# A change to a kernel

A Trainium2 kernel in Tile. Each change is traced through the code before it is run; then its result is given, and at the end why.

## The inputs

From the reference program:

~~~python
D_MODEL = 1024
BATCH = 1
SEQ = 1024
DEPTH = 1
D_MIX = D_MODEL
D_A = D_MIX // 2
D_B = D_MIX - D_A
HEAD_DIM = 64
N_GROUPS_A = D_A // HEAD_DIM
N_GROUPS_B = D_B // HEAD_DIM
K_SHORT = 3
K_CONFORMER = 31
K_FFN = 3
D_FF = 2816
D_IN = 3 * D_A + 2 * D_B
RMS_EPS = 1e-6
LN_EPS = 1e-5
kernel_name = "hybrid_shortconv_conformer_convffn_block"
_drawn_inputs = setup_inputs
def setup_inputs(seed: int = 0) -> dict:
    key = jax.random.key(seed)
    ks = jax.random.split(key, 16)
    f32 = jnp.float32
    def nrm(k, shape, scale):
        return jax.random.normal(k, shape, f32) * scale
    return {
        "x": jax.random.normal(ks[0], (BATCH, SEQ, D_MODEL), f32),
        "norm_mix_g": 1.0 + nrm(ks[1], (DEPTH, D_MODEL), 0.05),
        "w_in": nrm(ks[2], (DEPTH, D_MODEL, D_IN), D_MODEL ** -0.5),
        "conv_a_w": nrm(ks[3], (DEPTH, K_SHORT, D_A), K_SHORT ** -0.5),
        "conv_b_w": nrm(ks[4], (DEPTH, K_CONFORMER, D_B), K_CONFORMER ** -0.5),
        "conv_b_b": nrm(ks[5], (DEPTH, D_B), 0.02),
        "ln_b_g": 1.0 + nrm(ks[6], (DEPTH, D_B), 0.05),
        "ln_b_b": nrm(ks[7], (DEPTH, D_B), 0.02),
        "w_out": nrm(ks[8], (DEPTH, D_MIX, D_MODEL), D_MIX ** -0.5),
        "norm_ffn_g": 1.0 + nrm(ks[9], (DEPTH, D_MODEL), 0.05),
        "w_gate": nrm(ks[10], (DEPTH, D_MODEL, D_FF), D_MODEL ** -0.5),
        "w_up": nrm(ks[11], (DEPTH, D_MODEL, D_FF), D_MODEL ** -0.5),
        "conv_ffn_w": nrm(ks[12], (DEPTH, K_FFN, D_FF), K_FFN ** -0.5),
        "w_down": nrm(ks[13], (DEPTH, D_FF, D_MODEL), D_FF ** -0.5),
        "norm_final_g": 1.0 + nrm(ks[14], (D_MODEL,), 0.05),
    }
def setup_inputs(seed=0):
    import zlib
    import numpy as np
    out = dict(_drawn_inputs(seed))
    spreads = {}
    factors = {'conv_b_b': 4.19, 'ln_b_b': 7.642}
    for name, (base, spread) in spreads.items():
        noise = np.random.default_rng([zlib.crc32(name.encode()), seed]).standard_normal(out[name].shape)
        drawn = base * np.exp(spread * noise) if base else spread * noise
        out[name] = __import__('jax').numpy.asarray(drawn.astype(out[name].dtype))
    for name, factor in factors.items():
        out[name] = (out[name] * factor).astype(out[name].dtype)
    return out
~~~

## The kernel

This version passes the check below. Parts that the changes do not touch are left out, as marked.

~~~python
from contextlib import ExitStack
import concourse.bass as bass
import concourse.tile as tile
from concourse import mybir
from concourse._compat import with_exitstack
F32 = mybir.dt.float32
F32R = mybir.dt.float32r
AF = mybir.ActivationFunctionType
ALU = mybir.AluOpType
PSUM = bass.MemoryType.PSUM
P = 128
S = 1024
H = 512
D = 1024
KD = D // P
D_A = 512
NJ = D_A // P
NCT = 2560 // P
NF = 2816 // P
KC = 31
RMS_EPS = 1e-6
LN_EPS = 1e-5
NCH, PPC = 3, 3
NTAIL = NF - 2 * NCH * PPC
NHEAD = 2
UPAD = 16
PIECES = [(0, 192), (192, 384), (384, 512)]
OPS = ("B11", "B21", "T1", "T2", "T4", "T3", "B22")
WB, TB, NWU = 4, 5, 8
UW = S + 2 * UPAD
G_MIX, G_FFN, G_FIN = 0, 8, 16
W_A = 24
W_B = W_A + 3 * NJ
B_B = W_B + KC * NJ
LN_G = B_B + NJ
LN_B = LN_G + NJ
W_F = LN_B + NJ
NCONST = W_F + 3 * NF
@with_exitstack
def block_kernel(ctx: ExitStack, tc, xT, win01, win, wout, wgate, wup, wdown, consts, outT):
    nc = tc.nc
    def open_pool(name, bufs, side="left", **kw):
        return tc.alloc_tile_pool(name=name, bufs=bufs, side=side, reuse_waits="tile", **kw)
    cpool = open_pool("const", 1)
    apool = open_pool("arena", 1)
    wraw = open_pool("wraw", 2)
    wspl = open_pool("wspl", WB)
    dpool = tc.alloc_tile_pool(name="dram", bufs=1, space=bass.MemoryType.DRAM)
    ps = open_pool("ps", 6, space=PSUM)
    psm = open_pool("psm", 2, space=PSUM)
    ucp = open_pool("uc", 1, side="right")
    rrp = open_pool("rr", 1, side="right")
    tmp = open_pool("tmp", TB)
    accp = open_pool("accp", 1)
    stp = open_pool("stp", 1)
    cst = cpool.tile([P, NCONST], F32, name="cst")
    ones = cpool.tile([P, P], F32, name="ones")
    ones_r = cpool.tile([P, P], F32R, name="ones_r")
    eps_r = cpool.tile([P, 1], F32, name="eps_r")
    eps_l = cpool.tile([P, 1], F32, name="eps_l")
    R = [apool.tile([P, 8, H], F32R, name=f"r{i}") for i in range(6)]
    u = ucp.tile([P, NJ * UW], F32, name="u")
    c = ucp.tile([P, NJ * S], F32, name="c")
    rr = rrp.tile([P, 2 * S], F32, name="rr")
    h1 = [(R[0], R[1]), (R[2], R[3])]
# ... lines 66 to 70 left out
    xr = ub[:2] + cb + ub[2:]
    r1, rsq = rr[:, :S], rr[:, S:]
    r2 = r1
    def f32(ap):
        return ap.bitcast(F32)
    def pool(out, a, b, op):
        nc.gpsimd.tensor_tensor(out=out, in0=a, in1=b, op=op)
    def minus(eng, out, a, b):
        eng.tensor_tensor(out=out, in0=a, in1=b, op=ALU.subtract)
    def col(i):
        return cst[:, i : i + 1]
    def half(ap, h):
        return ap[h] if isinstance(ap, list) else ap[:, h * H : h * H + H]
    def scratch(name):
        return tmp.tile([P, S], F32, tag="t", name=name)
    def psum():
        return [ps.tile([P, H], F32, tag="mm", name="mm") for _ in range(2)]
    def urgent():
        return tc.high_priority(offset=3000)
# ... lines 90 to 94 left out
    N_IN = len(order)
    order += 2 * [("out", dt) for dt in range(KD)]
    N_OUT = len(order)
    def w_src(key):
        return (win if key[0] == "in" else wout)[key[1]]
    def hilo():
        return [wspl.tile([P, D], F32R, tag=t, name=t) for t in ("whi", "wlo")]
    def load_raw(p, tag, src, n=D):
        t = p.tile([P, n], F32, tag=tag, name=tag)
        nc.sync.dma_start(t, src)
        return t
    def split(y, hi, lo, lo_eng):
        nc.scalar.activation(hi, y, AF.Copy)
        minus(lo_eng, lo, y, f32(hi))
    prepped = {}
    def prep(idx):
        raw = load_raw(wraw, "raw", w_src(order[idx]))
        hi, lo = hilo()
        split(raw, hi, lo, nc.gpsimd if idx >= 6 else nc.vector)
        prepped[idx] = tuple(t.rearrange("p (k m) -> p k m", m=P) for t in (hi, lo))
    nprep = [0]
    def get(idx, ahead=2):
        while nprep[0] <= min(idx + ahead, len(order) - 1):
            prep(nprep[0])
            nprep[0] += 1
        return prepped[idx]
    def mm3(out, whi, wlo, hi, lo, first, last):
        nc.tensor.matmul(out, whi, hi, start=first, stop=False)
        nc.tensor.matmul(out, whi, lo, start=False, stop=False)
        nc.tensor.matmul(out, wlo, hi, start=False, stop=last)
    def mm_half(pt, w, acts, h):
        for k in range(KD):
            mm3(half(pt, h), w[0][:, k, :], w[1][:, k, :], *acts(h, k), k == 0, k == KD - 1)
    def mm_both(outs, ws, acts, hook=None):
        n = len(ws)
        for k, (wh, wl) in enumerate(ws):
# ... lines 131 to 134 left out
            if hook:
                hook(k)
    def mm_tile(idx, acts, hook=None):
        whi, wlo = get(idx)
        pt = psum()
        mm_both(pt, [(whi[:, k, :], wlo[:, k, :]) for k in range(KD)], acts, hook)
        return pt
    def total_parts(a, eng):
        st = stp.tile([P, S], F32R, tag="st", name="st")
        hi, lo = st[:, :H], st[:, H:]
        nc.scalar.activation(hi, a, AF.Copy)
        minus(eng, lo, a, f32(hi))
        return hi, lo
    def total_of(hi, lo):
        m = psm.tile([P, H], F32, tag="sm", name="total")
        nc.tensor.matmul(m, ones_r, hi, start=True, stop=False)
        nc.tensor.matmul(m, ones_r, lo, start=False, stop=True)
        return m
    def total(a, eng):
        return total_of(*total_parts(a, eng))
    def rstd(m, std, out, eps, n):
        nc.scalar.activation(std, m, AF.Sqrt, bias=eps, scale=1.0 / n)
        nc.vector.reciprocal(out, std)
    def a1(h, k):
        return h1[h][0][:, k, :], h1[h][1][:, k, :]
    nc.vector.memset(eps_r, RMS_EPS)
    nc.vector.memset(eps_l, LN_EPS)
    nc.vector.memset(ones, 1.0)
    nc.vector.memset(ones_r.bitcast(F32), 1.0)
    nc.vector.memset(R[5][:, 0, :].bitcast(F32), 1.0)
    wu = psm.tile([P, H], F32, tag="sm", name="wu")
    for _ in range(NWU):
        nc.tensor.matmul(wu, ones_r, R[5][:, 0, :], start=True, stop=True)
    warm = cpool.tile([P, 1], F32, name="warm")
    nc.scalar.activation(warm, eps_r, AF.Sqrt)
    def load_h1(h, k):
        hi, lo = h1[h]
        x = xs[h][:, k, :]
        nc.scalar.activation(hi[:, k, :], x, AF.Copy, scale=col(G_MIX + k))
        nc.vector.scalar_tensor_tensor(lo[:, k, :], x, col(G_MIX + k), f32(hi[:, k, :]), ALU.mult, ALU.subtract)
    acc1 = [accp.tile([P, H], F32, tag=f"acc{h}", name=f"acc1{h}") for h in range(2)]
# ... lines 176 to 186 left out
        std = scratch("std")[:, :H]
# ... lines 188 to 190 left out
    for i in range(2):
        w01.append([wspl.tile([P, D], F32R, tag=t, name=f"{t}{i}").rearrange("p (k m) -> p k m", m=P) for t in ("whi", "wlo")])
    nprep[0] = 2
    raw01 = rr.rearrange("p (k i m) -> p k i m", i=2, m=P)
    def load_w01(a, b):
        nc.scalar.dma_start(raw01[:, a:b], win01[:, a:b])
    def split_w01(a, b):
        for i, (hi, lo) in enumerate(w01):
            nc.vector.tensor_copy(hi[:, a:b, :], raw01[:, a:b, i, :])
            minus(nc.vector, lo[:, a:b, :], raw01[:, a:b, i, :], f32(hi[:, a:b, :]))
# ... lines 201 to 213 left out
    with tc.manual_schedule(engines={nc.tensor.engine}):
# ... lines 215 to 228 left out
        def late_stat(k):
            if k == 5:
                with urgent():
                    stat_h1(1)
        pg1 = mm_tile(2, a1, late_stat)
    def uj(j, a, n):
        return u[:, j * UW + a : j * UW + a + n]
    def b_tile(j, pg, pv):
        t = scratch(f"g{j}")
        with urgent():
            for h in range(2):
                g, r = half(t, h), half(r1, h)
                nc.vector.tensor_tensor(out=g, in0=pg[h], in1=r, op=ALU.mult)
                nc.scalar.activation(g, g, AF.Sigmoid)
                pool(g, g, r, ALU.mult)
                nc.vector.tensor_tensor(out=uj(j, UPAD + h * H, H), in0=pv[h], in1=g, op=ALU.mult)
    for j in range(NJ):
        nc.gpsimd.memset(uj(j, 0, UPAD), 0.0)
        nc.gpsimd.memset(uj(j, UPAD + S, UPAD), 0.0)
    def conv_b(j, h, dve=True):
        fin = half(cb[j], h)
        acc = psm.tile([P, H], F32, tag="sm", name="cv") if dve else fin
        for k in range(KC):
            src = uj(j, UPAD + h * H + k - KC // 2, H)
            w = col(W_B + j * KC + k)
            if k == 0:
                nc.scalar.activation(acc, src, AF.Identity, scale=w, bias=col(B_B + j))
            elif not dve:
                t = accp.tile([P, H], F32, tag=f"acc{k % 2}", name="tap")
                nc.scalar.activation(t, src, AF.Copy, scale=w)
                pool(acc, acc, t, ALU.add)
            else:
                nc.vector.scalar_tensor_tensor(fin if k == KC - 1 else acc, src, w, acc, ALU.mult, ALU.add)
            yield
# ... lines 263 to 268 left out
    def late():
        return tc.high_priority(offset=-LATE)
    LATE = 1200
# ... lines 272 to 310 left out
        s, std = half(ub[2 * h], 0), half(ub[2 * h], 1)
# ... lines 312 to 326 left out
    def y_of(h, k):
        t, j = (yA, k) if k < NJ else (yB, k - NJ)
        return t[h][:, j, :], t[h][:, NJ + j, :]
    def out_mm(pt, e, w, h, ks):
        for k in ks:
            mm3(half(pt, e), w[0][:, k, :], w[1][:, k, :], *y_of(h, k), k == 0, k == KD - 1)
    x2d = dpool.tile([KD, P, S], F32, name="x2d")
    yd = {o: dpool.tile([P, NCH * PPC, H], F32, name=f"yd{o}") for o in OPS}
    ytail = dpool.tile([NTAIL, P, S], F32, name="ytail")
    def out_done(pt, dt, h, acc):
        x = half(xr[dt], h)
        with urgent():
# ... lines 339 to 349 left out
    xop = {"B11": R[2], "B21": R[3], "T1": R[0], "T4": R[4], "T3": R[1], "B22": R[5]}
    def blk(d, h):
        return half(xr[d], h)
    def norm_x(h, ds):
        for d in ds:
            nc.vector.scalar_tensor_tensor(blk(d, h), blk(d, h), col(G_FFN + d), half(r2, h), ALU.mult, ALU.mult)
    def to_op(o, d0, h):
        for i in range(4):
            split(blk(d0 + i, h), xop[o][:, i, :], xop[o][:, 4 + i, :], nc.vector)
    def diff(d0, d1, dst, eng):
        for i in range(4):
            (da, ha), (db, hb), (dd, hd) = d0, d1, dst
            eng.tensor_tensor(out=blk(dd + i, hd), in0=blk(da + i, ha), in1=blk(db + i, hb), op=ALU.subtract)
    def stat_r2(h, acc):
        std = scratch("std")[:, :H]
        rstd(total(acc, nc.vector), std, half(r2, h), eps_r, D)
    HEAD = 4
    accs2 = [accp.tile([P, H], F32, tag=f"acc{h}", name=f"acc2{h}") for h in range(2)]
    for h in range(2):
        pts, ws = {}, {}
        def start(dt):
            ws[dt] = get(N_IN + 8 * h + dt, 0 if h == 0 and dt < HEAD else 2)
            if dt % 2 == 0:
                pts[dt // 2] = psum()
# ... lines 374 to 392 left out
    def g_job(f):
        raw = load_raw(wraw, "raw", wgate[f])
        hl = hilo()
        split(raw, *hl, nc.vector)
        return raw, hl
    def w_split(src, hl):
        split(load_raw(wraw, "raw", src), *hl, nc.vector)
        return hl
# ... lines 401 to 403 left out
    g2 = g_job(2)
    def parts(hl, a, n):
        return [t[:, a : a + n * P].rearrange("p (k m) -> p k m", m=P) for t in hl]
    def g_parts(hl, n):
        return {"A11": parts(hl, 0, n), "A12": parts(hl, n * P, n)}
    class Sums:
        def __init__(self, n, eng=None):
            self.n, self.w, self.eng = n, n * P, eng or nc.gpsimd
        def sum_of(self, a, b, op):
            t = wsum.tile([P, H], F32, tag="s", name="s")[:, : self.w]
            self.eng.tensor_tensor(out=t, in0=a, in1=b, op=op)
            return t
        def first(self, g, v):
            w, h12 = self.w, hilo()
            s1 = self.sum_of(v[:, :w], v[:, w : 2 * w], ALU.add)
            self.s2 = self.sum_of(s1, g[:, :w], ALU.subtract)
            for i, s in enumerate((s1, self.s2)):
                split(s, *[t[:, i * w : i * w + w] for t in h12], nc.vector)
            return {"S1": parts(h12, 0, self.n), "S2": parts(h12, w, self.n)}
        def second(self, g, v, pool22=None, h34=None):
            w = self.w
            h22 = [pool22.tile([P, H], F32R, tag=t, name=t) for t in ("ahi", "alo")] if pool22 else hilo()
            split(v[:, w : 2 * w], *[t[:, :w] for t in h22], nc.vector)
            h34 = h34 or hilo()
            s4 = self.s2
            self.eng.tensor_tensor(out=s4, in0=g[:, w : 2 * w], in1=s4, op=ALU.subtract)
            s3 = self.sum_of(g[:, :w], v[:, :w], ALU.subtract)
            for i, s in enumerate((s3, s4)):
                split(s, *[t[:, i * w : i * w + w] for t in h34], nc.vector)
            return {"A22": parts(h22, 0, self.n), "S3": parts(h34, 0, self.n), "S4": parts(h34, w, self.n)}
    def bank(name):
        return ps.tile([P, H], F32, tag="mm", name=name)
    def bank2(name):
        return psm.tile([P, H], F32, tag="sm", name=name)
    def copy_of(b, name):
        t = cpy.tile([P, H], F32, tag="c", name=name)
        nc.scalar.activation(t, b, AF.Copy)
        return t
    class Pair:
        def __init__(self, n, x):
            self.n, self.x, self.w = n, x, {}
        def mul(self, out, s, o, first=True):
            w, n = self.w[s], self.n
            for k in range(n):
                x = self.x(o, k)
                for wz, xz in ((0, 0), (0, 1), (1, 0)):
                    nc.tensor.matmul(
                        out, w[wz][:, k, :], x[xz], start=first and k + wz + xz == 0,
                        stop=k == n - 1 and wz == 1, skip_group_check=not first)
        def m1(self, copy=True):
            self.a = bank("a")
            self.mul(self.a, "A11", "B11")
            if copy:
                with urgent():
                    self.after1()
        def m2(self):
            self.b = bank2("b")
            self.mul(self.b, "A12", "B21")
            with urgent():
                self.after2()
        def m5(self):
            self.c = bank("c")
            self.mul(self.c, "S1", "T1")
            with urgent():
                self.after5()
        def m6(self):
            self.mul(self.a, "S2", "T2", False)
            with urgent():
                self.after6()
        def m4(self):
            self.d = bank2("d")
            self.mul(self.d, "A22", "T4")
            with urgent():
                self.after4()
        def m7(self):
            self.mul(self.a, "S3", "T3", False)
            with urgent():
                self.after7()
        def m3(self):
            self.mul(self.c, "S4", "B22", False)
            with urgent():
                self.after3()
            self.done()
    ys = {}
    def tt():
        return tp.tile([P, S], F32, tag="t", name="t")
    def ff_done(f, g, v):
        cc = tt()
        w = W_F + 3 * f
        nc.scalar.activation(cc, g, AF.Copy, scale=col(w + 1))
# ... lines 494 to 500 left out
        ys[f] = cc
        if f % 2 == 0:
            return
        ye, yo, t12, t34 = ys.pop(f - 1), ys.pop(f), tt(), tt()
        pool(half(t12, 0), half(ye, 1), half(ye, 0), ALU.subtract)
        pool(half(t12, 1), half(yo, 1), half(t12, 0), ALU.subtract)
        pool(half(t34, 0), half(yo, 1), half(ye, 1), ALU.subtract)
        pool(half(t34, 1), half(t12, 1), half(yo, 0), ALU.subtract)
        for o, t, h in (("B11", ye, 0), ("B21", yo, 0), ("T1", t12, 0), ("T2", t12, 1), ("T3", t34, 0), ("T4", t34, 1), ("B22", yo, 1)):
            nc.sync.dma_start(yd[o][:, f // 2, :], half(t, h))
    class Ffn(Pair):
        def __init__(self, f):
            super().__init__(4, lambda o, k: (xop[o][:, k, :], xop[o][:, 4 + k, :]))
            self.f, self.g, self.v = f, None, None
        def add(self, out, a, b, op=ALU.add):
            nc.vector.tensor_tensor(out=out, in0=a, in1=b, op=op)
        def after1(self):
            self.a0 = copy_of(self.a, "a0")
        def after2(self):
            self.g = tt()
            self.add(half(self.g, 0), self.a0, self.b)
        def after5(self):
            pass
        def after6(self):
            self.a1 = copy_of(self.a, "a1")
        def after4(self):
            pass
        def after7(self):
            a2 = copy_of(self.a, "a2")
            self.v = tt()
            self.add(half(self.v, 1), a2, self.c)
            self.add(half(self.v, 0), a2, self.d, ALU.subtract)
        def after3(self):
            self.add(half(self.g, 1), self.a1, self.c)
        def done(self):
            ff_done(self.f, self.g, self.v)
    class FirstHeld(Ffn):
        def after2(self):
            self.add(self.a0, self.a0, self.b)
        def after5(self):
            self.g = tt()
            nc.scalar.activation(half(self.g, 0), self.a0, AF.Copy)
    class Plain:
        def __init__(self, f):
            self.f = f
            self.w = [g_parts(hl, 4) for hl in cw[f]]
        def mul(self, out, e, s, x, first):
            for k in range(4):
                hi, lo = x[:, k, :], x[:, 4 + k, :]
                w = self.w[e][s]
                for wz, xz in ((0, hi), (0, lo), (1, hi)):
                    nc.tensor.matmul(
                        out, w[wz][:, k, :], xz, start=first and k == 0 and wz == 0 and xz is hi,
                        stop=not first and k == 3 and wz == 1)
        def first(self):
            self.held = []
            for e in range(2):
                b = bank("a")
                self.mul(b, e, "A11", xop["B11"], True)
                self.mul(b, e, "A12", xop["B21"], False)
                self.held.append(copy_of(b, "a0"))
        def second_a(self):
            self.c = [bank("c") for _ in range(2)]
            for e in range(2):
                self.mul(self.c[e], e, "A11", xop["B12"], True)
        def second_b(self):
            for e in range(2):
                self.mul(self.c[e], e, "A12", xop["B22"], False)
        def finish(self):
            out = []
            for e in range(2):
                t = tt()
                nc.scalar.activation(half(t, 0), self.held[e], AF.Copy)
                nc.scalar.activation(half(t, 1), self.c[e], AF.Copy)
                out.append(t)
            ff_done(self.f, *out)
    fp = [FirstHeld(f) if f == NHEAD else Ffn(f) for f in range(NF)]
    plain = [Plain(f) for f in range(NHEAD)]
    def raw_u(f):
        return load_raw(rup, "up", wup[f])
    def ff_prep(f):
        raw, hl = g_job(f)
        fp[f].w.update(g_parts(hl, 4))
        up, s = raw_u(f), Sums(4)
        fp[f].w.update(s.first(raw, up))
        fp[f].w.update(s.second(raw, up, a22p))
    V = nc.vector
    p2 = fp[NHEAD]
    p2.w.update(g_parts(g2[1], 4))
    with tc.manual_schedule(engines={nc.tensor.engine, V.engine}):
        with urgent():
            hl = total_parts(accs2[1], V)
        b = bank("a")
        plain[0].mul(b, 0, "A11", xop["B11"], True)
        with urgent():
            std = scratch("std")[:, :H]
            rstd(total_of(*hl), std, half(r2, 1), eps_r, D)
            norm_x(1, range(4))
        for p in (stp, accp, tmp):
            p.release()
        wsum = open_pool("wsum", 3)
        rup = open_pool("rup", 1)
        cpy = open_pool("cpy", 5)
        plain[0].mul(b, 0, "A12", xop["B21"], False)
        plain[0].held = [copy_of(b, "a0")]
        b = bank("a")
        plain[0].mul(b, 1, "A11", xop["B11"], True)
        plain[0].mul(b, 1, "A12", xop["B21"], False)
        plain[0].held.append(copy_of(b, "a0"))
        with urgent():
            norm_x(1, range(4, KD))
        rrp.release()
        xo6 = open_pool("xo6", 1)
        xop["T2"] = xop["B12"] = xo6.tile([P, 8, H], F32R, name="xt2")
        with urgent():
# ... lines 616 to 619 left out
        up2, s2 = raw_u(NHEAD), Sums(4, V)
        p2.w.update(s2.first(g2[0], up2))
        with urgent():
            diff((0, 1), (0, 0), (0, 0), V)
            to_op("T1", 0, 0)
        p2.m2()
        plain[0].second_a()
        plain[0].second_b()
        with urgent():
            diff((4, 1), (0, 0), (0, 0), V)
            diff((0, 0), (4, 0), (4, 0), V)
            diff((4, 1), (0, 1), (0, 1), V)
            to_op("T3", 0, 1)
            to_op("T4", 4, 0)
        plain[1].second_a()
        with urgent():
            to_op("T2", 0, 0)
        p2.w.update(s2.second(g2[0], up2))
        plain[1].second_b()
    ucp.release()
    a22p = open_pool("a22", 2, side="right")
    tp = open_pool("t", 6, side="right")
    with tc.manual_schedule(engines={nc.tensor.engine}):
        for p in plain:
            p.finish()
        for f in range(NHEAD, NF):
            p = fp[f]
            if f + 1 < NF:
                ff_prep(f + 1)
            if f > NHEAD:
                p.m1()
                fp[f - 1].m3()
                p.m2()
            p.m5()
            p.m6()
            p.m4()
            p.m7()
        fp[-1].m3()
    xo6.release()
    tp.release()
    xrp = open_pool("xr", 1, side="right")
    xd = [xrp.tile([P, 2, S], F32, name=f"xd{i}") for i in (3, 2, 1, 0)][::-1]
    rup2 = open_pool("rup2", 1)
    ysp = open_pool("ys", 2)
    W3 = PPC * P
    rblocks = [R[i][:, j, :] for i in (2, 3, 0, 4, 1, 5) for j in range(8)]
    def xblock(o, k, z):
        return rblocks[OPS.index(o) * 2 * PPC + z * PPC + k]
    def stage(src):
        t = ysp.tile([P, H], F32, tag="ys", name="ys")
        nc.sync.dma_start(t, src)
        return t
    def load_ops(ch, ops):
        for o in ops:
            for k in range(PPC):
                split(stage(yd[o][:, ch * PPC + k, :]), xblock(o, k, 0), xblock(o, k, 1), nc.vector)
    def load_d(p, tag, d, ch):
        t = p.tile([P, 2 * W3], F32, tag=tag, name=tag)
        f0 = 2 * PPC * ch
        for e in range(2):
            nc.sync.dma_start(
                t[:, e * W3 : e * W3 + W3].rearrange("p (f m) -> p f m", m=P),
                wdown[d, :, f0 : f0 + 2 * PPC].rearrange("p (f e) m -> p e f m", e=2)[:, e])
        return t
    w34 = [R[5][:, 2 + 3 * e : 5 + 3 * e, :].rearrange("p b t -> p (b t)") for e in range(2)]
    class Down(Pair):
        def __init__(self, ch, dp):
            super().__init__(PPC, lambda o, k: (xblock(o, k, 0), xblock(o, k, 1)))
            self.ch, self.dp, self.e = ch, dp, dp % 2
        def prep1(self):
            self.raw = load_d(wraw, "raw", 2 * self.dp, self.ch)
            hl = [t[:, : 2 * W3] for t in hilo()]
            split(self.raw, *hl, nc.vector)
            self.w.update(g_parts(hl, PPC))
        def prep2(self):
            self.up = load_d((rup, rup2)[self.e], "up", 2 * self.dp + 1, self.ch)
            self.s = Sums(PPC)
            self.w.update(self.s.first(self.raw, self.up))
        def prep3(self):
            t = w34[self.e]
            self.w.update(self.s.second(self.raw, self.up, a22p, (t[:, : 2 * W3], t[:, 2 * W3 :])))
        def out(self, m, h):
            return half(xd[self.dp][:, m, :], h)
        def add(self, m, h, b, op=ALU.add):
            nc.vector.tensor_tensor(out=self.out(m, h), in0=self.out(m, h), in1=b, op=op)
        def add_copy(self, m, h, t):
            pool(self.out(m, h), self.out(m, h), t, ALU.add)
        def after1(self):
            self.add_copy(0, 0, copy_of(self.a, "a0"))
        def after2(self):
            self.add(0, 0, self.b)
        def after5(self):
            self.add(1, 1, self.c)
        def after6(self):
            self.add(0, 1, self.a)
        def after4(self):
            self.add(1, 0, self.d, ALU.subtract)
        def after7(self):
            a2 = copy_of(self.a, "a2")
            self.add_copy(1, 1, a2)
            self.add_copy(1, 0, a2)
        def after3(self):
            self.add(0, 1, self.c)
        def done(self):
            pass
    couples = [[Down(ch, 2 * i + e) for e in range(2)] for ch in range(NCH) for i in range(2)]
    def down_prep(i):
        for p in couples[i]:
            p.prep1()
        for p in couples[i]:
            p.prep2()
    def load_xd(dp):
        for e in range(2):
            nc.sync.dma_start(xd[dp][:, e, :], x2d[2 * dp + e])
    with tc.manual_schedule(engines={nc.tensor.engine}):
        load_ops(0, OPS[:3])
        load_xd(0)
        down_prep(0)
        load_ops(0, OPS[3:])
        for dp in range(1, KD // 2):
            load_xd(dp)
        for i, pair in enumerate(couples):
            ch = pair[0].ch
            for p in pair:
                p.m1()
            if i:
                for p in couples[i - 1]:
                    p.m3()
            if ch and i % 2 == 0:
                load_ops(ch, OPS[-1:])
            for p in pair:
                p.prep3()
            if i + 1 < len(couples):
                down_prep(i + 1)
            for step in ("m2", "m5", "m6", "m4", "m7"):
                for p in pair:
                    getattr(p, step)()
            if i % 2 and ch + 1 < NCH:
                load_ops(ch + 1, OPS[:-1])
    free = rblocks[:16]
    def yblock(h, i, z):
        return free[h * 8 + 2 * i + z]
    def load_tail(h):
        for i in range(NTAIL):
            split(stage(ytail[i, :, h * H : h * H + H]), yblock(h, i, 0), yblock(h, i, 1), nc.vector)
    tw = {}
    def tail_prep(dp):
        hl = hilo()
        for e in range(2):
            d = 2 * dp + e
            raw = wraw.tile([P, NTAIL * P], F32, tag="raw", name="rawt")
            nc.sync.dma_start(raw.rearrange("p (f m) -> p f m", m=P), wdown[d, :, NF - NTAIL :])
            a = e * NTAIL * P
            sl = [t[:, a : a + NTAIL * P] for t in hl]
            split(raw, *sl, nc.vector)
            tw[d] = parts(sl, 0, NTAIL)
    def tail_mm(b, d, h):
        for i in range(NTAIL):
            mm3(b, tw[d][0][:, i, :], tw[d][1][:, i, :], yblock(h, i, 0), yblock(h, i, 1), i == 0, i == NTAIL - 1)
# ... lines 779 to 781 left out
    with tc.manual_schedule(engines={nc.tensor.engine}):
        for d in range(2):
            b0.append(bank("y"))
            tail_mm(b0[d], d, 0)
        for p in couples[-1]:
            p.m3()
    load_tail(1)
    for p in (ysp, rup2, cpy, rup, wsum):
        p.release()
    tq = open_pool("tq", 4)
    acc3 = open_pool("acc3", 1)
    st3 = open_pool("st3", 1)
    xf = [xd[d // 2][:, d % 2, :] for d in range(KD)]
    rf = acc3.tile([P, S], F32, name="rf")
    def scr(name):
        return tq.tile([P, S], F32, tag="t", name=name)
    accs = [acc3.tile([P, H], F32, name=f"acc3{h}") for h in range(2)]
    def total3_parts(a):
        st = st3.tile([P, S], F32R, tag="st", name="st")
        split(a, st[:, :H], st[:, H:], nc.vector)
        return st[:, :H], st[:, H:]
    def total3(hi, lo):
        m = bank2("total")
        nc.tensor.matmul(m, ones_r, hi, start=True, stop=False)
        nc.tensor.matmul(m, ones_r, lo, start=False, stop=True)
        return m
    def scale(d, h):
        x = half(xf[d], h)
        nc.scalar.activation(x, x, AF.Copy, scale=col(G_FIN + d))
    def done(b, d, h):
        x = half(xf[d], h)
        nc.vector.tensor_tensor(out=x, in0=b, in1=x, op=ALU.add)
        sq = scr("sq")[:, :H] if d else accs[h]
        nc.scalar.activation(sq, x, AF.Square)
        if d:
            nc.vector.tensor_tensor(out=accs[h], in0=accs[h], in1=sq, op=ALU.add)
    def fin(d, h, a, b, eng):
        x = xf[d][:, h * H + a : h * H + b]
        eng.tensor_tensor(out=x, in0=x, in1=rf[:, h * H + a : h * H + b], op=ALU.mult)
    def store(dp, h, a, b):
        src = xd[dp][:, :, h * H + a : h * H + b]
        nc.sync.dma_start(outT[2 * dp : 2 * dp + 2, :, h * H + a : h * H + b].rearrange("k p t -> p k t"), src)
    with tc.manual_schedule(engines={nc.tensor.engine}):
        for d in range(KD):
            if d >= 2:
                if d % 2 == 0:
# ... lines 828 to 832 left out
    with tc.manual_schedule(engines={e.engine for e in (nc.tensor, nc.vector, nc.scalar, nc.gpsimd)}):
        for d in range(KD - 1):
            b = bank("y")
            tail_mm(b, d, 1)
            if d == 1:
                m0 = total3(*hp)
            done(b, d, 1)
            scale(d, 1)
            if d == 0:
                hp = total3_parts(accs[0])
            if d == 1:
                std = scr("std")[:, :H]
                nc.scalar.activation(std, m0, AF.Sqrt, bias=eps_r, scale=1.0 / D)
            if d == 2:
                nc.vector.reciprocal(rf[:, :H], std)
                for dd in range(KD):
                    fin(dd, 0, 0, H, nc.gpsimd)
                    if dd % 2:
                        store(dd // 2, 0, 0, H)
        last = bank("y")
        tail_mm(last, KD - 1, 1)
        x = half(xf[KD - 1], 1)
        sq, std = scr("sq")[:, :H], scr("std")[:, :H]
        ms = []
        for a, b in PIECES:
            nc.vector.tensor_tensor(out=x[:, a:b], in0=last[:, a:b], in1=x[:, a:b], op=ALU.add)
            nc.vector.tensor_tensor(out=sq[:, a:b], in0=x[:, a:b], in1=x[:, a:b], op=ALU.mult)
            m = bank("total")
            nc.tensor.matmul(m[:, a:b], ones, accs[1][:, a:b], start=True, stop=False)
            nc.tensor.matmul(m[:, a:b], ones, sq[:, a:b], start=False, stop=True)
            ms.append(m)
        for (a, b), m in zip(PIECES, ms):
# ... lines 865 to 867 left out
            nc.vector.reciprocal(rf[:, H + a : H + b], std[:, a:b])
            for d0, eng in ((0, nc.vector), (4, nc.gpsimd)):
                for d in range(d0, d0 + 4):
                    fin(d, 1, a, b, eng)
                for dp in (d0 // 2, d0 // 2 + 1):
                    store(dp, 1, a, b)
    for p in (st3, acc3, tq, xrp, a22p, psm, ps, dpool, wspl, wraw, apool, cpool):
        p.release()
def kernel(**inputs):
    import numpy as np
    import concourse.bacc as bacc
    from concourse.bass_utils import run_bass_kernel_spmd
    a = {k: np.asarray(v) for k, v in inputs.items()}
    def cols(w, n):
        return w.reshape(KD, P, n, P).transpose(2, 1, 0, 3).reshape(n, P, D)
    def per(v, n):
        return v.reshape(n, P).T
    def taps(w, n):
        return w.reshape(-1, n, P).transpose(2, 1, 0).reshape(P, -1)
    win = cols(a["w_in"][0], NCT)
    arrays = {
        "xT": a["x"][0].T.reshape(KD, P, 2, H).transpose(2, 1, 0, 3),
        "win01": win[[16, 12]].reshape(2, P, KD, P).transpose(1, 2, 0, 3),
        "win": win,
        "wout": cols(a["w_out"][0], KD),
        "wgate": cols(a["w_gate"][0], NF),
        "wup": cols(a["w_up"][0], NF),
        "wdown": a["w_down"][0].reshape(NF, P, KD, P).transpose(2, 1, 0, 3),
        "consts": np.concatenate(
            [
                per(a["norm_mix_g"][0], KD),
                per(a["norm_ffn_g"][0], KD),
                per(a["norm_final_g"], KD),
                taps(a["conv_a_w"][0], NJ),
                taps(a["conv_b_w"][0], NJ),
                per(a["conv_b_b"][0], NJ),
                per(a["ln_b_g"][0], NJ),
                per(a["ln_b_b"][0], NJ),
                taps(a["conv_ffn_w"][0], NF),
            ],
            axis=1,
        ),
    }
    arrays = {k: np.ascontiguousarray(v) for k, v in arrays.items()}
    nc = bacc.Bacc("TRN2", target_bir_lowering=False, num_devices=1)
    args = [nc.dram_tensor(k, v.shape, F32, kind="ExternalInput").ap() for k, v in arrays.items()]
    out = nc.dram_tensor("outT", (KD, P, S), F32, kind="ExternalOutput").ap()
    with tile.TileContext(nc, schedule_with_timeline_sim=True) as tc:
        block_kernel(tc, *args, out)
    r = run_bass_kernel_spmd(nc, [arrays], core_ids=[0])
    y = r.results[0]["outT"].reshape(D, S).T
    return np.ascontiguousarray(y)[None]
~~~

## The check

Each version is built for the chip and then run in the instruction-level simulator with its race detector on. The run must end, and the outputs must be finite and agree with the reference within bounds. A version can fail by a data race, a semaphore race, a deadlock, NaN or inf, wrong values, a read of memory that it has not written, or a refusal by the build. The simulator fills memory that was never written with NaN and refuses most reads of bytes that still belong to an earlier tile. Tile gives a tile its slot at its first write; tiles of one tag take their slots in the order in which the code first writes them, while other ready work may be reordered; a deadlock over slots is found when the kernel is built. The race detector takes semaphore waits and drains, with what follows from them, as order. Queue order serves between TensorE's matmuls and transposes, except in the row-tile case below; on another engine it does not order a compute instruction's write after an earlier compute instruction's read, whatever the distance. It also counts as data races, when nothing orders them, two engines on one PSUM bank and 32-partition quadrant, reads included; two matmuls from different row tiles of one tiling mode into one bank and quadrant; and two Pool instructions in which different Q7 cores both read or both write the same 16 partitions, the cores being counted from each operand's start partition. A wait on an engine's compute instruction covers its earlier compute instructions. Most reads of SBUF or PSUM bytes last written under another tensor's name are refused, padding included.

## Change 1, to the kernel above

~~~diff
--- before.py
+++ after.py
@@ -25,9 +25,9 @@
 NHEAD = 2
 UPAD = 16
 PIECES = [(0, 192), (192, 384), (384, 512)]
-OPS = ("B11", "B21", "T1", "T2", "T4", "T3", "B22")
+OPS = ("B11", "T2", "B21", "T3", "T1", "T4", "B22")
 WB, TB, NWU = 4, 5, 8
-UW = S + 2 * UPAD
+UW = S + UPAD
 G_MIX, G_FFN, G_FIN = 0, 8, 16
 W_A = 24
 W_B = W_A + 3 * NJ
@@ -54,12 +54,12 @@
     accp = open_pool("accp", 1)
     stp = open_pool("stp", 1)
     cst = cpool.tile([P, NCONST], F32, name="cst")
-    ones = cpool.tile([P, P], F32, name="ones")
     ones_r = cpool.tile([P, P], F32R, name="ones_r")
+    ones = ones_r.bitcast(F32)
     eps_r = cpool.tile([P, 1], F32, name="eps_r")
     eps_l = cpool.tile([P, 1], F32, name="eps_l")
     R = [apool.tile([P, 8, H], F32R, name=f"r{i}") for i in range(6)]
-    u = ucp.tile([P, NJ * UW], F32, name="u")
+    u = ucp.tile([P, NJ * UW + UPAD], F32, name="u")
     c = ucp.tile([P, NJ * S], F32, name="c")
     rr = rrp.tile([P, 2 * S], F32, name="rr")
     h1 = [(R[0], R[1]), (R[2], R[3])]
@@ -160,7 +160,6 @@
     nc.vector.memset(eps_r, RMS_EPS)
     nc.vector.memset(eps_l, LN_EPS)
     nc.vector.memset(ones, 1.0)
-    nc.vector.memset(ones_r.bitcast(F32), 1.0)
     nc.vector.memset(R[5][:, 0, :].bitcast(F32), 1.0)
     wu = psm.tile([P, H], F32, tag="sm", name="wu")
     for _ in range(NWU):
@@ -244,7 +243,7 @@
                 nc.vector.tensor_tensor(out=uj(j, UPAD + h * H, H), in0=pv[h], in1=g, op=ALU.mult)
     for j in range(NJ):
         nc.gpsimd.memset(uj(j, 0, UPAD), 0.0)
-        nc.gpsimd.memset(uj(j, UPAD + S, UPAD), 0.0)
+    nc.gpsimd.memset(uj(NJ, 0, UPAD), 0.0)
     def conv_b(j, h, dve=True):
         fin = half(cb[j], h)
         acc = psm.tile([P, H], F32, tag="sm", name="cv") if dve else fin
@@ -409,28 +408,26 @@
     class Sums:
         def __init__(self, n, eng=None):
             self.n, self.w, self.eng = n, n * P, eng or nc.gpsimd
-        def sum_of(self, a, b, op):
-            t = wsum.tile([P, H], F32, tag="s", name="s")[:, : self.w]
-            self.eng.tensor_tensor(out=t, in0=a, in1=b, op=op)
-            return t
+        def op(self, i, a, b, op):
+            self.eng.tensor_tensor(out=self.t[:, i * self.w : (i + 1) * self.w], in0=a, in1=b, op=op)
+        def both(self, hl):
+            split(self.t, *[t[:, : 2 * self.w] for t in hl], nc.vector)
+            return parts(hl, 0, self.n), parts(hl, self.w, self.n)
         def first(self, g, v):
-            w, h12 = self.w, hilo()
-            s1 = self.sum_of(v[:, :w], v[:, w : 2 * w], ALU.add)
-            self.s2 = self.sum_of(s1, g[:, :w], ALU.subtract)
-            for i, s in enumerate((s1, self.s2)):
-                split(s, *[t[:, i * w : i * w + w] for t in h12], nc.vector)
-            return {"S1": parts(h12, 0, self.n), "S2": parts(h12, w, self.n)}
+            w = self.w
+            self.t = wsum.tile([P, S], F32, tag="s", name="s")[:, : 2 * w]
+            self.op(0, v[:, :w], v[:, w : 2 * w], ALU.add)
+            self.op(1, self.t[:, :w], g[:, :w], ALU.subtract)
+            s1, s2 = self.both(hilo())
+            return {"S1": s1, "S2": s2}
         def second(self, g, v, pool22=None, h34=None):
             w = self.w
             h22 = [pool22.tile([P, H], F32R, tag=t, name=t) for t in ("ahi", "alo")] if pool22 else hilo()
             split(v[:, w : 2 * w], *[t[:, :w] for t in h22], nc.vector)
-            h34 = h34 or hilo()
-            s4 = self.s2
-            self.eng.tensor_tensor(out=s4, in0=g[:, w : 2 * w], in1=s4, op=ALU.subtract)
-            s3 = self.sum_of(g[:, :w], v[:, :w], ALU.subtract)
-            for i, s in enumerate((s3, s4)):
-                split(s, *[t[:, i * w : i * w + w] for t in h34], nc.vector)
-            return {"A22": parts(h22, 0, self.n), "S3": parts(h34, 0, self.n), "S4": parts(h34, w, self.n)}
+            self.op(1, g[:, w : 2 * w], self.t[:, w : 2 * w], ALU.subtract)
+            self.op(0, g[:, :w], v[:, :w], ALU.subtract)
+            s3, s4 = self.both(h34 or hilo())
+            return {"A22": parts(h22, 0, self.n), "S3": s3, "S4": s4}
     def bank(name):
         return ps.tile([P, H], F32, tag="mm", name=name)
     def bank2(name):
@@ -471,8 +468,7 @@
             with urgent():
                 self.after6()
         def m4(self):
-            self.d = bank2("d")
-            self.mul(self.d, "A22", "T4")
+            self.mul(self.a, "A22", "T4", False)
             with urgent():
                 self.after4()
         def m7(self):
@@ -505,7 +501,7 @@
         pool(half(t12, 0), half(ye, 1), half(ye, 0), ALU.subtract)
         pool(half(t12, 1), half(yo, 1), half(t12, 0), ALU.subtract)
         pool(half(t34, 0), half(yo, 1), half(ye, 1), ALU.subtract)
-        pool(half(t34, 1), half(t12, 1), half(yo, 0), ALU.subtract)
+        pool(half(t34, 1), half(yo, 0), half(t12, 1), ALU.subtract)
         for o, t, h in (("B11", ye, 0), ("B21", yo, 0), ("T1", t12, 0), ("T2", t12, 1), ("T3", t34, 0), ("T4", t34, 1), ("B22", yo, 1)):
             nc.sync.dma_start(yd[o][:, f // 2, :], half(t, h))
     class Ffn(Pair):
@@ -519,17 +515,20 @@
         def after2(self):
             self.g = tt()
             self.add(half(self.g, 0), self.a0, self.b)
-        def after5(self):
-            pass
         def after6(self):
             self.a1 = copy_of(self.a, "a1")
+        def after7(self):
+            self.a2 = copy_of(self.a, "a2")
+            self.v1()
+        def after5(self):
+            self.v1()
+        def v1(self):
+            self.n57 = getattr(self, "n57", 0) + 1
+            if self.n57 == 2:
+                self.v = tt()
+                self.add(half(self.v, 1), self.a2, self.c)
         def after4(self):
-            pass
-        def after7(self):
-            a2 = copy_of(self.a, "a2")
-            self.v = tt()
-            self.add(half(self.v, 1), a2, self.c)
-            self.add(half(self.v, 0), a2, self.d, ALU.subtract)
+            nc.scalar.activation(half(self.v, 0), self.a, AF.Copy)
         def after3(self):
             self.add(half(self.g, 1), self.a1, self.c)
         def done(self):
@@ -540,6 +539,7 @@
         def after5(self):
             self.g = tt()
             nc.scalar.activation(half(self.g, 0), self.a0, AF.Copy)
+            self.v1()
     class Plain:
         def __init__(self, f):
             self.f = f
@@ -585,28 +585,27 @@
         fp[f].w.update(s.first(raw, up))
         fp[f].w.update(s.second(raw, up, a22p))
     V = nc.vector
-    p2 = fp[NHEAD]
+    p2, p3 = fp[NHEAD], fp[NHEAD + 1]
     p2.w.update(g_parts(g2[1], 4))
     with tc.manual_schedule(engines={nc.tensor.engine, V.engine}):
         with urgent():
             hl = total_parts(accs2[1], V)
         b = bank("a")
         plain[0].mul(b, 0, "A11", xop["B11"], True)
+        plain[0].mul(b, 0, "A12", xop["B21"], False)
+        b1 = bank("a")
+        plain[0].mul(b1, 1, "A11", xop["B11"], True)
         with urgent():
             std = scratch("std")[:, :H]
             rstd(total_of(*hl), std, half(r2, 1), eps_r, D)
             norm_x(1, range(4))
         for p in (stp, accp, tmp):
             p.release()
-        wsum = open_pool("wsum", 3)
+        wsum = open_pool("wsum", 2)
         rup = open_pool("rup", 1)
         cpy = open_pool("cpy", 5)
-        plain[0].mul(b, 0, "A12", xop["B21"], False)
-        plain[0].held = [copy_of(b, "a0")]
-        b = bank("a")
-        plain[0].mul(b, 1, "A11", xop["B11"], True)
-        plain[0].mul(b, 1, "A12", xop["B21"], False)
-        plain[0].held.append(copy_of(b, "a0"))
+        plain[0].mul(b1, 1, "A12", xop["B21"], False)
+        plain[0].held = [copy_of(b, "a0"), copy_of(b1, "a0")]
         with urgent():
             norm_x(1, range(4, KD))
         rrp.release()
@@ -627,7 +626,7 @@
         plain[0].second_b()
         with urgent():
             diff((4, 1), (0, 0), (0, 0), V)
-            diff((0, 0), (4, 0), (4, 0), V)
+            diff((4, 0), (0, 0), (4, 0), V)
             diff((4, 1), (0, 1), (0, 1), V)
             to_op("T3", 0, 1)
             to_op("T4", 4, 0)
@@ -639,40 +638,45 @@
     ucp.release()
     a22p = open_pool("a22", 2, side="right")
     tp = open_pool("t", 6, side="right")
+    last = [fp[-2], fp[-1]]
     with tc.manual_schedule(engines={nc.tensor.engine}):
         for p in plain:
             p.finish()
-        for f in range(NHEAD, NF):
+        ff_prep(NHEAD + 1)
+        p2.m5()
+        p2.m6()
+        p3.m1()
+        p2.m7()
+        p3.m2()
+        p2.m4()
+        p2.m3()
+        ff_prep(NHEAD + 2)
+        p3.m6()
+        p3.m5()
+        p3.m7()
+        fp[NHEAD + 2].m1()
+        p3.m4()
+        for f in range(NHEAD + 2, NF - 2):
             p = fp[f]
-            if f + 1 < NF:
-                ff_prep(f + 1)
-            if f > NHEAD:
+            ff_prep(f + 1)
+            if f > NHEAD + 2:
                 p.m1()
-                fp[f - 1].m3()
-                p.m2()
+            fp[f - 1].m3()
+            p.m6()
+            p.m2()
+            p.m7()
             p.m5()
-            p.m6()
             p.m4()
-            p.m7()
-        fp[-1].m3()
-    xo6.release()
-    tp.release()
-    xrp = open_pool("xr", 1, side="right")
-    xd = [xrp.tile([P, 2, S], F32, name=f"xd{i}") for i in (3, 2, 1, 0)][::-1]
-    rup2 = open_pool("rup2", 1)
-    ysp = open_pool("ys", 2)
     W3 = PPC * P
-    rblocks = [R[i][:, j, :] for i in (2, 3, 0, 4, 1, 5) for j in range(8)]
+    rblocks = [R[i][:, j, :] for i in (2, 3, 1, 0, 4, 5) for j in range(8)]
     def xblock(o, k, z):
         return rblocks[OPS.index(o) * 2 * PPC + z * PPC + k]
-    def stage(src):
-        t = ysp.tile([P, H], F32, tag="ys", name="ys")
-        nc.sync.dma_start(t, src)
-        return t
-    def load_ops(ch, ops):
-        for o in ops:
-            for k in range(PPC):
-                split(stage(yd[o][:, ch * PPC + k, :]), xblock(o, k, 0), xblock(o, k, 1), nc.vector)
+    def load_split(hi, lo, src):
+        nc.sync.dma_start(f32(lo), src)
+        split(f32(lo), hi, lo, nc.vector)
+    def load_op(ch, o):
+        for k in range(PPC):
+            load_split(xblock(o, k, 0), xblock(o, k, 1), yd[o][:, ch * PPC + k, :])
     def load_d(p, tag, d, ch):
         t = p.tile([P, 2 * W3], F32, tag=tag, name=tag)
         f0 = 2 * PPC * ch
@@ -699,25 +703,23 @@
             t = w34[self.e]
             self.w.update(self.s.second(self.raw, self.up, a22p, (t[:, : 2 * W3], t[:, 2 * W3 :])))
         def out(self, m, h):
-            return half(xd[self.dp][:, m, :], h)
+            return half(xf[2 * self.dp + m], h)
         def add(self, m, h, b, op=ALU.add):
             nc.vector.tensor_tensor(out=self.out(m, h), in0=self.out(m, h), in1=b, op=op)
         def add_copy(self, m, h, t):
             pool(self.out(m, h), self.out(m, h), t, ALU.add)
         def after1(self):
             self.add_copy(0, 0, copy_of(self.a, "a0"))
+        def after6(self):
+            self.add(0, 1, self.a)
         def after2(self):
             self.add(0, 0, self.b)
+        def after7(self):
+            self.add(1, 1, self.a)
         def after5(self):
             self.add(1, 1, self.c)
-        def after6(self):
-            self.add(0, 1, self.a)
         def after4(self):
-            self.add(1, 0, self.d, ALU.subtract)
-        def after7(self):
-            a2 = copy_of(self.a, "a2")
-            self.add_copy(1, 1, a2)
-            self.add_copy(1, 0, a2)
+            self.add(1, 0, self.a)
         def after3(self):
             self.add(0, 1, self.c)
         def done(self):
@@ -728,40 +730,77 @@
             p.prep1()
         for p in couples[i]:
             p.prep2()
-    def load_xd(dp):
-        for e in range(2):
-            nc.sync.dma_start(xd[dp][:, e, :], x2d[2 * dp + e])
+    def load_xd(d):
+        nc.sync.dma_start(xf[d], x2d[d])
+    STEPS = (("m6", "T2"), ("m2", "B21"), ("m7", "T3"), ("m5", "T1"), ("m4", "T4"))
     with tc.manual_schedule(engines={nc.tensor.engine}):
-        load_ops(0, OPS[:3])
-        load_xd(0)
+        ff_prep(NF - 1)
+        last[0].m1()
+        fp[NF - 3].m3()
+        last[1].m1()
+        load_op(0, "B11")
+        for p in last:
+            p.m2()
+        load_op(0, "T2")
+        for p in last:
+            p.m6()
+        xo6.release()
+        rup2 = open_pool("rup2", 1)
+        xlp = open_pool("xl", 1)
+        xd2 = xlp.tile([P, S], F32, name="xd2")
+        xd0 = xlp.tile([P, 2, S], F32, name="xd0")
+        for p in last:
+            p.m7()
+        load_op(0, "B21")
+        load_op(0, "T3")
         down_prep(0)
-        load_ops(0, OPS[3:])
-        for dp in range(1, KD // 2):
-            load_xd(dp)
+        for d in range(2):
+            nc.sync.dma_start(xd0[:, d, :], x2d[d])
+        for p in last:
+            p.m5()
+        load_op(0, "T1")
+        nc.sync.dma_start(xd2, x2d[2])
+        for p in last:
+            p.m4()
+        load_op(0, "T4")
+        for p in last:
+            p.m3()
+        load_op(0, "B22")
+    tp.release()
+    xrp = open_pool("xr", 1, side="right")
+    xd3 = xrp.tile([P, S], F32, name="xd3")
+    xdr = [xrp.tile([P, 2, S], F32, name=f"xr{i}") for i in range(2)]
+    xf = [xd0[:, 0, :], xd0[:, 1, :], xd2, xd3] + [t[:, e, :] for t in xdr for e in range(2)]
+    with tc.manual_schedule(engines={nc.tensor.engine}):
+        for d in range(3, KD):
+            load_xd(d)
         for i, pair in enumerate(couples):
             ch = pair[0].ch
+            reload = i % 2 and ch + 1 < NCH
             for p in pair:
                 p.m1()
             if i:
                 for p in couples[i - 1]:
                     p.m3()
+            if reload:
+                load_op(ch + 1, "B11")
             if ch and i % 2 == 0:
-                load_ops(ch, OPS[-1:])
+                load_op(ch, "B22")
             for p in pair:
                 p.prep3()
             if i + 1 < len(couples):
                 down_prep(i + 1)
-            for step in ("m2", "m5", "m6", "m4", "m7"):
+            for step, o in STEPS:
                 for p in pair:
                     getattr(p, step)()
-            if i % 2 and ch + 1 < NCH:
-                load_ops(ch + 1, OPS[:-1])
+                if reload:
+                    load_op(ch + 1, o)
     free = rblocks[:16]
     def yblock(h, i, z):
         return free[h * 8 + 2 * i + z]
     def load_tail(h):
         for i in range(NTAIL):
-            split(stage(ytail[i, :, h * H : h * H + H]), yblock(h, i, 0), yblock(h, i, 1), nc.vector)
+            load_split(yblock(h, i, 0), yblock(h, i, 1), ytail[i, :, h * H : h * H + H])
     tw = {}
     def tail_prep(dp):
         hl = hilo()
@@ -786,24 +825,14 @@
         for p in couples[-1]:
             p.m3()
     load_tail(1)
-    for p in (ysp, rup2, cpy, rup, wsum):
-        p.release()
-    tq = open_pool("tq", 4)
-    acc3 = open_pool("acc3", 1)
-    st3 = open_pool("st3", 1)
-    xf = [xd[d // 2][:, d % 2, :] for d in range(KD)]
-    rf = acc3.tile([P, S], F32, name="rf")
+    rf = rup.tile([P, S], F32, tag="up", name="rf")
     def scr(name):
-        return tq.tile([P, S], F32, tag="t", name=name)
-    accs = [acc3.tile([P, H], F32, name=f"acc3{h}") for h in range(2)]
-    def total3_parts(a):
-        st = st3.tile([P, S], F32R, tag="st", name="st")
-        split(a, st[:, :H], st[:, H:], nc.vector)
-        return st[:, :H], st[:, H:]
-    def total3(hi, lo):
+        return cpy.tile([P, H], F32, tag="c", name=name)
+    acc3 = wsum.tile([P, S], F32, tag="s", name="acc")
+    accs = [half(acc3, h) for h in range(2)]
+    def total3(a):
         m = bank2("total")
-        nc.tensor.matmul(m, ones_r, hi, start=True, stop=False)
-        nc.tensor.matmul(m, ones_r, lo, start=False, stop=True)
+        nc.tensor.matmul(m, ones, a, start=True, stop=True)
         return m
     def scale(d, h):
         x = half(xf[d], h)
@@ -811,7 +840,7 @@
     def done(b, d, h):
         x = half(xf[d], h)
         nc.vector.tensor_tensor(out=x, in0=b, in1=x, op=ALU.add)
-        sq = scr("sq")[:, :H] if d else accs[h]
+        sq = scr("sq") if d else accs[h]
         nc.scalar.activation(sq, x, AF.Square)
         if d:
             nc.vector.tensor_tensor(out=accs[h], in0=accs[h], in1=sq, op=ALU.add)
@@ -819,8 +848,13 @@
         x = xf[d][:, h * H + a : h * H + b]
         eng.tensor_tensor(out=x, in0=x, in1=rf[:, h * H + a : h * H + b], op=ALU.mult)
     def store(dp, h, a, b):
-        src = xd[dp][:, :, h * H + a : h * H + b]
-        nc.sync.dma_start(outT[2 * dp : 2 * dp + 2, :, h * H + a : h * H + b].rearrange("k p t -> p k t"), src)
+        cols = slice(h * H + a, h * H + b)
+        if dp == 1:
+            for d in (2, 3):
+                nc.sync.dma_start(outT[d, :, cols], xf[d][:, cols])
+            return
+        src = (xd0, None, *xdr)[dp][:, :, cols]
+        nc.sync.dma_start(outT[2 * dp : 2 * dp + 2, :, cols].rearrange("k p t -> p k t"), src)
     with tc.manual_schedule(engines={nc.tensor.engine}):
         for d in range(KD):
             if d >= 2:
@@ -835,13 +869,11 @@
             b = bank("y")
             tail_mm(b, d, 1)
             if d == 1:
-                m0 = total3(*hp)
+                m0 = total3(accs[0])
             done(b, d, 1)
             scale(d, 1)
-            if d == 0:
-                hp = total3_parts(accs[0])
             if d == 1:
-                std = scr("std")[:, :H]
+                std = scr("std")
                 nc.scalar.activation(std, m0, AF.Sqrt, bias=eps_r, scale=1.0 / D)
             if d == 2:
                 nc.vector.reciprocal(rf[:, :H], std)
@@ -852,7 +884,7 @@
         last = bank("y")
         tail_mm(last, KD - 1, 1)
         x = half(xf[KD - 1], 1)
-        sq, std = scr("sq")[:, :H], scr("std")[:, :H]
+        sq, std = scr("sq"), scr("std")
         ms = []
         for a, b in PIECES:
             nc.vector.tensor_tensor(out=x[:, a:b], in0=last[:, a:b], in1=x[:, a:b], op=ALU.add)
@@ -871,7 +903,7 @@
                     fin(d, 1, a, b, eng)
                 for dp in (d0 // 2, d0 // 2 + 1):
                     store(dp, 1, a, b)
-    for p in (st3, acc3, tq, xrp, a22p, psm, ps, dpool, wspl, wraw, apool, cpool):
+    for p in (xlp, rup2, cpy, rup, wsum, xrp, a22p, psm, ps, dpool, wspl, wraw, apool, cpool):
         p.release()
 def kernel(**inputs):
     import numpy as np
~~~

### Trace

1. The diff, hunk by hunk.
 - `OPS` is reordered; `UW` goes from 1056 to 1040, and `u` gets 16 tail columns.
 - `ones` becomes an F32 view of `ones_r`; one memset goes.
 - The right-pad memsets become one `uj(NJ, 0, UPAD)`.
 - `Sums` keeps one [P, S] tile, tag "s", with one split per pair of sums.
 - `m4` adds into bank `a`; T4 changes sign in `ff_done` and in `diff`.
 - `Ffn` gets `v1`; `after4`, `after5` and `after7` change.
 - `plain[0]` uses two banks `b` and `b1`; `wsum` has 2 bufs.
 - The feature loop is reordered, and the last two features are interleaved with `load_op`.
 - `rblocks` is permuted; `ysp` goes, and `load_split` loads by DMA into `lo`.
 - `xd` becomes `xd0`, `xd2`, `xd3` and `xdr`, with new pools `xl` and `rup2`.
 - The final phase takes `rf`, `scr` and `accs` from `rup`, `cpy` and `wsum`; `total3` is one fp32 matmul.

2. Does the shared pad of `u` hold? The right pad of j starts at j*1040+16+1024 = (j+1)*1040, which is `uj(j+1, 0, UPAD)`, zeroed by its own memset. For j=3 it starts at 4160, and `uj(4, 0, 16)` covers 4160..4175 of 4176. The furthest conv read is h=1, k=30: start 16+512+15 = 543, end 1055, under 1056. The first start is 16-15 = 1. All of it is zero or data. The `ub` views are in lines left out; the verdict does not rest on them.

3. `ones`: `nc.vector.memset(ones, 1.0)` writes all 512 bytes of tile `ones_r`, so both the F32R and F32 readers see 1.0 under one tensor name. The removed memset wrote the same bytes through the same kind of view.

4. Space, in bytes per partition, rounded to 32. Const is 960+512+3*32 = 1568. Arena 98304, wraw 8192, wspl 32768: sum 140832.
 - With wsum 8192, rup 4096, cpy 10240 and xo6 16384 the left side is 179744.
 - Before `ucp.release()`, `u` is 16704 and `c` 16384, giving 212832. The limit is about 208 KiB, so almost nothing remains.
 - Afterwards a22 8192 and t 24576 give 212512; about 300 remain.
 - Early phase: 140832 + tmp 20480 + accp 4096 + stp 4096 + 33088 + rr 8192 = 210784.
 - Late phase: 163360 + rup2 3072 + xl 12288 + a22 8192 + xr 20480 = 207392.
 Each fits on the printed tiles. The 192 bytes from `u` and 512 from `ones` are what make room.

5. Algebra. a = P1, then +S2·T2 (`a1`), +S3·T3 (`a2`), +A22·T4. The old result was `a2 - d` with T4 = T2-B21. Now T4 = B21-T2: `diff((4, 0), (0, 0), (4, 0), V)` has blk(0,0) = T2 and blk(4,0) = B21, and `ff_done` uses `half(yo, 0)` minus `half(t12, 1)`. The signs agree in both halves of the kernel.

6. `Sums`: t0 = v0+v1 and t1 = t0-g0; after the split, t1 = g1-t1 and t0 = g0-v0. These are S1, S2, S4, S3, and `both` returns slots 0 and 1 as S3 and S4. For n=3, w=384 and 768 columns are split; `w34` has 1536 columns, two parts of 768. The overwrite of t after the split's reads is tracked by Tile, and the accesses are on the same named tile.

7. Is `c` read for `v` before `m3` adds to it? `v1` writes `v` on its second call, after both m5 and m7. p2 runs m5, m6, m7, m4, m3; `FirstHeld.after5` also calls `v1`. p3 runs m6, m5, m7, m4 and m3 in the loop's first trip. The loop runs m6, m2, m7, m5, m4; the last pair has m7, m5, m4, m3. `after4` always finds `self.v`. `Down` adds `c` to (1,1) at m5 and to (0,1) at m3, as needed.

8. Coverage of features: the loop is f=4..19, preparing 5..20 and finishing 3..18. `ff_prep(3)`, `ff_prep(4)` and `ff_prep(21)` are outside. m3 comes for 2, 3..18, 19, 20, 21 in order, so `ys.pop(f - 1)` finds its partner. m1 of 4 is issued early and skipped in the loop.

9. Could wspl's four slots per tag deadlock? p2 holds S12, A22 and S34 (G2 went with `p2.m2()`), so G3 takes the fourth. m5 and m6 free S12 for S12_3; `p3.m2` frees G3 for S34_3, before p3.m7 needs it. At the end: G20, S12_20, S34_20 and S34_19 fill it; m3 of 19 precedes `last[1].m1()` and frees one for G21. The two m2 free two, for S12_21 and S34_21. m5 and m3 then free slots for `down_prep(0)`, whose tiles are needed only in the next block. No cycle.

10. Other rings. cpy at the end: a1 and a2 of two features are 4 of 5. tp: at m3 of 20 there are g, v, g, v, cc = 5 of 6; unseen lines of `ff_done` could take one more and still fit. wsum: two Downs take both slots, freed by `prep3` before the next `down_prep`. wraw, rup, rup2 and a22 follow the same pairing. PSUM: a and c for two features are 4 of 6, and b twice fills the 2 of `psm`; `d` no longer asks for one. `b` and `b1` are two banks, copied before later users.

11. Overwritten operands. B11 takes blocks 0-5 (R2) after both m1. T2 takes 6-11 (R2, R3) after both m2. B21 and T3 take 12-23 (R3, R1) after m7. T1 takes 24-29 (R0) after m5; T4 30-35 (R0, R4) after m4; B22 36-41 (R4, R5[0:2]) after m3. `w34` has R5[2:8], disjoint. In the chunk loop each op is reloaded after its step on the odd couple, and B22 on the next even one, after `couples[i - 1]`'s m3. `xo6` is released after both m6, the last T2 readers, and its successors are first filled by DMA.

12. `load_split`: the DMA fills `f32(lo)` from F32 DRAM, so there is no cast. Scalar reads it into `hi`, then Vector writes lo = lo - hi with identical input and output patterns. Scalar's read and Vector's write are tracked on R. Both matmul operands end with F32R writes. The `yd` chunk 0 comes from features 0..5, stored long before.

13. Final phase: `xf` has eight entries and is bound before any `Down.out` call. `store` maps dp 0 to `xd0`, 1 to rows 2 and 3, 2 and 3 to `xdr`. `rf` is 4096 bytes, the size of tag "up". `accs` are F32 halves, accs[0] complete before `total3(accs[0])`; fp32 ones by 512 moving columns is one bank. `scr` keeps at most std and a few sq in 5 slots. The release list unwinds xl, rup2, cpy, rup, wsum, then xr, a22 in stack order.

14. Nothing found fails. The riskiest accesses are the tight space window, closed by 212832 against about 208 KiB, and the early loads into R, closed by `load_op` standing after the last `m` step on each operand. Left-out lines (`ub`, `cw`, part of `ff_done`) keep some doubt. The forecast is a pass.

Verdict before the run: it passes the check (chance of passing: 85 in 100).

### Result

The version passed the check. It also gave the right result on a Trainium2 chip.

## Why change 1 passed

A near version deadlocked:

~~~text
DeadlockException: Deadlock detected!
Tile whi_5330 (needed by I-5332, InstActivation from kernel.py::107) is waiting for a slot of tag 'whi' (without tag= or offset=, a tile's tag is its name) of pool 'wspl' (bufs=4); all of that tag's slots are held by whi_5072, whi_5196, whi_5205, whi_5215.
Tile raw_5541 (needed by I-5542, InstDMACopy from kernel.py::684) is waiting for a slot of tag 'raw' (without tag= or offset=, a tile's tag is its name) of pool 'wraw' (bufs=2); all of that tag's slots are held by raw_5328, raw_5534.
[cut]
~~~

From that version to this one:

~~~diff
--- before.py
+++ after.py
@@ -736,8 +736,11 @@
     with tc.manual_schedule(engines={nc.tensor.engine}):
         ff_prep(NF - 1)
+        last[0].m1()
+        fp[NF - 3].m3()
+        last[1].m1()
+        load_op(0, "B11")
         for p in last:
-            p.m1()
-        fp[NF - 3].m3()
-        load_op(0, "B11")
+            p.m2()
+        load_op(0, "T2")
         for p in last:
             p.m6()
@@ -747,7 +750,4 @@
         xd2 = xlp.tile([P, S], F32, name="xd2")
         xd0 = xlp.tile([P, 2, S], F32, name="xd0")
-        for p in last:
-            p.m2()
-        load_op(0, "T2")
         for p in last:
             p.m7()
~~~

It holds because the order on TensorE frees a `whi` slot before the first matmul that reads the tile waiting for it. The code rule is: `wspl` has `WB` = 4 slots per tag, and `manual_schedule` fixes TensorE order.

At `ff_prep(NF - 1)` the four are S34 of 19 and G, S12, S34 of 20. G of 21 needs one. S34 of 19 is free only after `fp[NF - 3].m3()`; G of 20 only after its m2; S12 of 20 only after m6 and m5. Here `fp[NF - 3].m3()` stands before `last[1].m1()`, the first reader of G of 21.

In the near version both m1 came first, so m1 of 21 waited for G of 21, which waited for the m3 queued behind it. The message fits: `whi_5330` lacks a slot and four are held. Likely it is G of 21, since `raw_5328`, just before it, is still held; the message names no features. `raw_5541`, waiting at a `wraw` load, is likely a follower.

With only that mended, S12 of 21 would still need a slot before m6 of 21, while both m2 stood later: a second cycle by the code (not run). Placing both `p.m2()` before `p.m6()` removes it.

The build deadlock gave no program for a chip; this version passed there too.

The trace in hindsight. Step 9 decided it: it names the four holders, says m3 of 19 "precedes `last[1].m1()` and frees one for G21", and that the two m2 serve S12 and S34 of 21. That is the near version's cycle, closed. One detail in step 1 is false: it calls `rup2` a new pool, but the printed kernel already opens `rup2 = open_pool("rup2", 1)`, and the change only moves it; the verdict does not rest on it. The sums in step 4 recount exactly (212832, 212512, 210784, 207392); it leaves out the window with `tp` still open beside `rup2` and `xl`, 211488, which also fits. Step 9 runs no middle trip of the slots; m3 of f-1, m2 and m5 of f free the three needed. Step 14 ranks space and loads into R as riskiest, above this ring. Steps 2 and 10 touch left-out lines (`ub`, part of `ff_done`); the pass settles those doubts for this build.

To carry over. When matmul steps are reordered under a manual TensorE schedule, list for each weight tile which step frees its slot, and check that this step stands before the first matmul that reads the tile waiting for it.
